# A change to a kernel

A Trainium2 kernel in raw Bass. Each change is traced through the code before it is run; then its result is given, and at the end why.

## The inputs

From the reference program:

~~~python
D_MODEL = 1024
BATCH = 1
SEQ = 1024
DEPTH = 2
DEC_BATCH = 8
DEC_SEQ = 1
PAST_LEN = 1024
PAGE_SIZE = 128
N_MIXERS = 2
N_ATTN_LAYERS = (DEPTH + N_MIXERS - 1) // N_MIXERS
N_RET_LAYERS = DEPTH // N_MIXERS
ATTN_HEAD_DIM = 64
ATTN_HEADS = D_MODEL // ATTN_HEAD_DIM
ATTN_KV_HEADS = 4
WINDOW = 128
ROPE_THETA = 10000.0
RET_KEY_DIM = 256
RET_HEADS = D_MODEL // RET_KEY_DIM
RET_VALUE_DIM = 2 * RET_KEY_DIM
RET_CHUNK = 128
D_FF = 256 * ((8 * D_MODEL // 3 + 255) // 256)
CONV_WIDTH = 3
LN_EPS = 1e-5
GN_EPS = 1e-5
DEEPNORM_ALPHA = (2.0 * DEPTH) ** 0.25
DEEPNORM_BETA = (8.0 * DEPTH) ** -0.25
kernel_name = 'swa_sink_retention_convffn_step'
_drawn_inputs = setup_inputs
def setup_inputs(seed: int = 0) -> dict:
    key = jax.random.key(seed)
    ks = jax.random.split(key, 20)
    def nrm(k, shape, scale):
        return jax.random.normal(k, shape, jnp.float32) * scale
    qkv_dim = (ATTN_HEADS + 2 * ATTN_KV_HEADS) * ATTN_HEAD_DIM
    ret_in_dim = 2 * RET_HEADS * RET_KEY_DIM + 2 * RET_HEADS * RET_VALUE_DIM
    return {
        'x_prompt': nrm(ks[0], (BATCH, SEQ, D_MODEL), 1.0),
        'x_sample': nrm(ks[1], (DEC_BATCH, DEC_SEQ, D_MODEL), 1.0),
        'cache_k_win': nrm(ks[2], (N_ATTN_LAYERS, DEC_BATCH, WINDOW, ATTN_KV_HEADS, ATTN_HEAD_DIM), 1.0),
        'cache_v_win': nrm(ks[3], (N_ATTN_LAYERS, DEC_BATCH, WINDOW, ATTN_KV_HEADS, ATTN_HEAD_DIM), 1.0),
        'state_ret': nrm(ks[4], (N_RET_LAYERS, DEC_BATCH, RET_HEADS, RET_KEY_DIM, RET_VALUE_DIM), 0.1),
        'state_conv': nrm(ks[5], (DEPTH, DEC_BATCH, CONV_WIDTH - 1, D_FF), 1.0),
        'attn_w_qkv': nrm(ks[6], (N_ATTN_LAYERS, D_MODEL, qkv_dim), D_MODEL ** -0.5),
        'attn_sinks': nrm(ks[7], (N_ATTN_LAYERS, ATTN_HEADS), 0.5),
        'attn_w_o': nrm(ks[8], (N_ATTN_LAYERS, ATTN_HEADS * ATTN_HEAD_DIM, D_MODEL), DEEPNORM_BETA * (ATTN_HEADS * ATTN_HEAD_DIM) ** -0.5),
        'ret_w_in': nrm(ks[9], (N_RET_LAYERS, D_MODEL, ret_in_dim), D_MODEL ** -0.5),
        'ret_w_o': nrm(ks[10], (N_RET_LAYERS, RET_HEADS * RET_VALUE_DIM, D_MODEL), DEEPNORM_BETA * (RET_HEADS * RET_VALUE_DIM) ** -0.5),
        'ffn_w_in': nrm(ks[11], (DEPTH, D_MODEL, 2 * D_FF), D_MODEL ** -0.5),
        'ffn_conv_w': nrm(ks[12], (DEPTH, CONV_WIDTH, D_FF), CONV_WIDTH ** -0.5),
        'ffn_conv_b': nrm(ks[13], (DEPTH, D_FF), 0.02),
        'ffn_w_out': nrm(ks[14], (DEPTH, D_FF, D_MODEL), DEEPNORM_BETA * D_FF ** -0.5),
        'ln_mix_g': 1.0 + nrm(ks[15], (DEPTH, D_MODEL), 0.02),
        'ln_mix_b': nrm(ks[16], (DEPTH, D_MODEL), 0.02),
        'ln_ffn_g': 1.0 + nrm(ks[17], (DEPTH, D_MODEL), 0.02),
        'ln_ffn_b': nrm(ks[18], (DEPTH, D_MODEL), 0.02),
    }
def setup_inputs(seed=0):
    import zlib
    import numpy as np
    out = dict(_drawn_inputs(seed))
    spreads = {}
    factors = {'attn_sinks': 46.471, 'ffn_conv_b': 8.0}
    for name, (base, spread) in spreads.items():
        noise = np.random.default_rng([zlib.crc32(name.encode()), seed]).standard_normal(out[name].shape)
        drawn = base * np.exp(spread * noise) if base else spread * noise
        out[name] = __import__('jax').numpy.asarray(drawn.astype(out[name].dtype))
    for name, factor in factors.items():
        out[name] = (out[name] * factor).astype(out[name].dtype)
    return out
~~~

## The kernel

This version passes the check below. Parts that the changes do not touch are left out, as marked.

~~~python
import math
import numpy as np
import concourse.bass as bass
from concourse import mybir
from contextlib import ExitStack
F32 = mybir.dt.float32
F32R = mybir.dt.float32r
ALU = mybir.AluOpType
ACT = mybir.ActivationFunctionType
AXX = mybir.AxisListType.X
P = 128
D = 1024
SEQ = 1024
NS = 8
TOK = SEQ + NS
KT = D // P
NCH = 3
CH = TOK // NCH
HD = 64
NG = 4
GH = 4
W = 128
NB = SEQ // W
# ... lines 24 to 34 left out
RAW = 3
# ... lines 36 to 38 left out
TOP = 229312
# ... lines 40 to 73 left out
def slab_table():
    slot, last = [], []
    for g in range(NG):
        for j in range(5):
            slot.append(j)
            last.append(J["qkv", g, NB] if j < 3 else J["ao", g, 23])
    def ffn(L, perm):
# ... lines 81 to 88 left out
        ends += [J["fin", L, 23]] * 4
        for e in ends:
            slot.append(perm[(len(slot) - n0) % 6])
            last.append(e)
# ... lines 93 to 95 left out
    for h in range(RH):
        for j in range(NT):
            slot.append((0, 1, 2, 5, 3, 4)[j % 6] if h == 0 else j % 4)
            last.append(max(J["p", h, j, ch] for ch in range(NCH)))
    o0 = len(slot)
    for h in range(RH):
        for j in range(4):
            slot.append(j)
            q = 2 * KT + 2 * j + 1
            last.append(J["o", h, q] if h < RH - 1 else J["o3", 0, q])
    f1 = len(slot)
    ffn(1, (4, 5, 0, 1, 2, 3))
    return slot, last, f0, r0, o0, f1
SLOT, LAST, S_F0, S_R, S_O, S_F1 = slab_table()
N_SLABS = len(SLOT)
def due_table():
    due, held = [], {}
    for s in range(N_SLABS):
        due.append(max(due[-1] if due else 0, held.get(SLOT[s], 0)))
        held[SLOT[s]] = LAST[s]
# ... lines 116 to 122 stand in the diff
        seen[p] += 1
        on_pool.append(p)
        nth.append(seen[p])
    return on_pool, nth
LO_POOL, LO_NTH = lo_table()
def f_slab(L, t, kind):
    base = S_F0 if L == 0 else S_F1
    n = t // 2
    return base + (2 * t + kind if t < 4 else 8 + 6 * (n - 2) + 2 + 2 * (t % 2) + kind)
def f_down(L, n):
    base = S_F0 if L == 0 else S_F1
    return base + (8 + 6 * n if n < NBLK - 2 else 62 + 2 * (n - NBLK + 2))
def up_index(L, t, ch):
    return L * FT * NCH + (ch * BATCH + t if t < BATCH else t * NCH + ch)
def evac_table():
    ev, adds, pairs, plain = {}, 0, 0, 0
    for key in JOBS:
        kind = key[0]
        if kind in ("ao", "dn", "fin", "o", "o3"):
            adds += 1
            ev[key] = ("yadd", adds)
        elif kind == "up":
            ev[key] = ("a_in" if key[3] == 0 else "gate", up_index(key[1], key[2], key[4]) + 1)
        elif kind == "p":
# ... lines 147 to 153 left out
EV = evac_table()
def last_square(K, ft):
    return K.ab[:, ft // 3, ft % 3 * CH:(ft % 3 + 1) * CH]
def att_bank(g, q):
    if q < 8:
# ... lines 159 to 170 stand in the diff
        elif kind == "up":
            _, L, t, which, ch = key
            b = 2 * t + which if t < BATCH else 3 * which + ch
        elif kind == "dn":
            b = (6, 7, 0, 1)[key[3] % 4]
        elif kind == "fin":
            b = key[2] % 6
        elif kind == "p":
            i = J[key] - J["p", key[1], *ret_jobs(key[1])[0]]
            b = i % 6 if key[1] == 0 and i < 12 else i % 3
        elif kind == "o":
# ... lines 182 to 184 left out
        bank[key] = b
        before[key] = held.get(b)
# ... lines 187 to 216 left out
SEMS = ("w_mean raw_in0 raw_in1 raw_in2 hi_done lo_pool lo_done jobs x_in0 x_in1 x_in2 x_in3 c_in e_in g_in x_hi x_lo yadd "
        "n_sum n_acc n_mean n_half n_cent n_sq n_sum2 n_var n_std n_inv n_scaled n_dx n_px n_x n_hi n_lo y_out "
        "f_in border a_in conv keep silu gate h_hi h_lo f_out "
        "p_in prod rot plain out_r0 out_r1 out_p0 out_p1").split()
ATT_SEMS = ("table_in turn_in cache_in rope_t v_in v_fp qk back t_hi t_lo score shifted small small2 expd "
            "inv probs pt pt_in heads heads_hi heads_lo kv_out win_out s_sc s_scc "
# ... lines 223 to 226 left out
            "s_out oin0 oin1 oin2 oin3 oin4 oin5").split()
def after(eng, sem, value):
# ... lines 229 to 237 stand in the diff
    return slice(2 * CH + part.start, 2 * CH + part.stop), part
def att_before(g, q):
    same = [r for r in range(q) if att_bank(g, r) == att_bank(g, q)]
    return same[-1] if same else None
# ... lines 242 to 247 left out
def build(nc, A):
    ctx = ExitStack()
    with ctx:
        K = Kit()
        K.A = A
        K.S = {n: ctx.enter_context(nc.semaphore(n)) for n in SEMS}
        K.T = {n: ctx.enter_context(nc.semaphore("a_" + n)) for n in ATT_SEMS}
        K.R = {n: ctx.enter_context(nc.semaphore("r_" + n)) for n in RET_SEMS}
        K.bank = [ctx.enter_context(nc.psum_tensor(f"bank{n}", [P, 512], F32)) for n in range(8)]
        def place(at):
            here = [at]
            def sb(name, shape, dt=F32):
                size = 4 * math.prod(shape[1:])
                t = nc.alloc_sbuf_tensor_at(name, shape, dt, offset=here[0], align_bytes=32)
                here[0] += (size + 31) // 32 * 32
# ... lines 263 to 268 stand in the diff
        K.wl = sb("wl", [P, 6, SLAB], F32R)
        K.xh = sb("xh", [P, KT, TOK], F32R)
        K.xl = sb("xl", [P, KT, TOK], F32R)
        K.y = sb("y", [P, KT, TOK])
        K.ident = sb("ident", [P, P])
        K.ones = sb("ones", [P, P])
        K.gbs = sb("gbs", [P, 4, 2, KT])
        K.eps = sb("eps", [P, 1])
        K.warm = sb("warm", [P, 1])
        K.taps = sb("taps", [P, FT * 4])
        K.past = sb("past", [P, FT, 2, NS])
        K.cout = sb("cout", [P, FT * 10])
        sb = place(REGION)
        K.ab = sb("f_ab", [P, 3, 2 + TOK])
        K.cv = sb("f_cv", [P, 3, CH])
        K.hh = sb("f_hh", [P, 2, 2, TOK], F32R)
# ... lines 285 to 291 stand in the diff
        K.a_vs = sb("a_vs", [NS, HD])
        K.a_qk = sb("a_qk", [P, 2, 384])
        K.a_prob = sb("a_prob", [P, 2, GH, 2 * W])
        K.a_st = sb("a_st", [P, 8, GH])
        K.a_pt = sb("a_pt", [P, 2, GH * W])
        K.a_oh = sb("a_oh", [P, 2, TOK], F32R)
        K.a_ol = sb("a_ol", [P, 2, TOK], F32R)
        K.a_sq = sb("a_sq", [HD, 5, NS])
        K.a_kc = sb("a_kc", [HD, NS, W])
        K.a_vc = sb("a_vc", [P, NS, HD])
        K.a_ss = sb("a_ss", [P, 32])
        K.a_new = sb("a_new", [32, NS + 1])
        K.a_of = sb("a_of", [P, 2, NS])
        K.a_sp = sb("a_sp", [32, W + 1])
        K.a_sst = sb("a_sst", [32, 8])
        K.a_spt = sb("a_spt", [P, 32])
        K.a_dg = sb("a_dg", [32, 32])
        K.a_pn = sb("a_pn", [NS, 32])
        K.mask = sb("mask", [P, 3 * W])
        K.sinkb = sb("sinkb", [P, NG * GH])
        K.sinkc = sb("sinkc", [32, NG])
        K.same = sb("same", [32, NS])
        K.a_t1 = sb("a_t1", [P, 2, 320])
        K.a_t2 = sb("a_t2", [P, 2, 320])
        sb("a_gap", [P, 1024])
        K.a_sm = sb("a_sm", [P, GH, 2 * W])
        K.a_qh = sb("a_qh", [P, 256], F32R)
        K.a_ql = sb("a_ql", [P, 256], F32R)
        K.a_kh = sb("a_kh", [P, KR * W], F32R)
        K.a_kl = sb("a_kl", [P, KR * W], F32R)
        K.cosT = sb("cosT", [P, NB + 1, 32])
        K.sinT = sb("sinT", [P, NB + 1, 32])
        sb = place(REGION)
        K.cosR = sb("cosR", [P, TOK])
        K.sinR = sb("sinR", [P, TOK])
        K.prod = sb("p_prod", [P, 4, CH])
        K.rot = sb("p_rot", [P, 2, 2, CH])
        K.plain = sb("p_plain", [P, 2, CH])
        K.obh = sb("r_obh", [P, 4, W], F32R)
        K.obl = sb("r_obl", [P, 4, W], F32R)
        K.ga = sb("r_ga", [P, RV])
        K.ob = K.ga[:, :].rearrange("p (a n) -> p a n", a=4)
        K.xv = sb("r_xv", [NS, RV])
        K.xu = sb("r_xu", [NS, RV])
        K.xo = sb("r_xo", [P, 4, NS])
        K.xoh = sb("r_xoh", [P, 4, NS], F32R)
        K.xol = sb("r_xol", [P, 4, NS], F32R)
        K.xs = sb("r_xs", [P, 2, NT, NS])
        K.st6 = sb("r_st6", [P, 6])
        K.st = sb("r_st", [P, 8])
        K.xst6 = sb("r_xst6", [NS, 6])
        K.xst = sb("r_xst", [NS, 8])
        K.dec = sb("r_dec", [P, 2, W + 5])
        K.state = sb("r_state", [P, 2, RV])
        K.s0 = sb("r_s0", [P, 2, 2, RV])
        K.vb = sb("r_vb", [P, RV])
        K.cxq = sb("r_cxq", [P, 2, 4, W])
        K.cxv = sb("r_cxv", [P, 4, W])
        K.cxg = sb("r_cxg", [P, 2, 4, W])
        K.kdh = sb("r_kdh", [P, RK], F32R)
        K.kdl = sb("r_kdl", [P, RK], F32R)
        K.inn = sb("r_inn", [P, W])
        K.ih = sb("r_ih", [P, W], F32R)
        K.il = sb("r_il", [P, W], F32R)
        K.qm = sb("r_qm", [P, 2, NS, NS])
        K.k16 = sb("r_k16", [P, 2, NS])
        K.m8 = sb("r_m8", [P, NS, NS])
        sb = place(BASE + 4 * SLAB * (RAW + 4))
        K.sh = sb("r_sh", [P, 2, RV], F32R)
        K.vh = sb("r_vh", [P, RV], F32R)
        K.qkh = sb("r_qkh", [P, 2, W], F32R)
        sb = place(BASE + 4 * SLAB * (RAW + 6 + 4))
        K.sl = sb("r_sl", [P, 2, RV], F32R)
        K.vl = sb("r_vl", [P, RV], F32R)
        K.qkl = sb("r_qkl", [P, 2, W], F32R)
# ... lines 367 to 382 left out
def wait_slab(eng, S, s):
    eng.wait_ge(S["lo_pool"] if LO_POOL[s] else S["lo_done"], LO_NTH[s])
# ... lines 385 to 391 left out
def tensor_engine(pe, K):
    S, T, R, bank = K.S, K.T, K.R, K.bank
    wh, wl, xh, xl, ident = K.wh, K.wl, K.xh, K.xl, K.ident
# ... lines 395 to 417 left out
    def mean(u):
        b = bank[ln_bank(u)[0]]
        pe.wait_ge(S["n_sum"], u + 1)
        if u == 0:
            pe.wait_ge(K.T["table_in"], 80)
        after(pe, S["n_cent"], u)
        pe.matmul(b[:, 0:CH], K.ones[:, :], K.ms[:, :], start=True, stop=True).then_inc(S["n_mean"], 1)
# ... lines 425 to 431 left out
    def last_var():
        b = bank[ln_bank(11)[0]]
        pe.wait_ge(S["n_cent"], 12)
# ... lines 435 to 440 left out
    def attention(g):
        last = g == NG - 1
# ... lines 443 to 446 left out
        def project(b):
# ... lines 448 to 456 left out
            if last and b == NB:
                pe.wait_ge(S["yadd"], 24 * g + 3)
# ... lines 459 to 480 left out
        def scores(b):
# ... lines 482 to 485 left out
            if b >= 1:
                pe.wait_ge(T["shifted"], GH * (NB * g + b))
# ... lines 488 to 500 left out
        def turn_probs(b):
# ... lines 502 to 504 left out
            for t in range(0 if b else 1, 2):
                for h in range(GH):
                    for half in range(2):
                        r, at = slice(HD * half, HD * half + HD), HD * (GH * t + h)
                        mm = pe.transpose(bank[5 + half][:, at:at + HD], K.a_prob[r, b % 2, h, t * W:(t + 1) * W], ident[r, r])
            mm.then_inc(T["pt"], 1)
        def values(b):
# ... lines 512 to 517 stand in the diff
                    mm = pe.matmul(bank[7][HD * odd:HD * odd + HD, 0:2 * W], K.a_v[:, (b - t if own_first(b) else b - 1 + t) % VR, :],
                                   K.a_pt[:, t, :].rearrange("p (j h n) -> p j h n", j=2, h=2)[:, :, odd, :],
                                   start=(t == first), stop=(t == 1))
            mm.then_inc(T["heads"], 1)
        def sample_scores():
            pe.wait_ge(T["t_lo"], (2 * NB + 1) * (g + 1))
# ... lines 524 to 531 stand in the diff
            pe.matmul(bank[2][0:32, W:W + 1], ident[0:32, 0:32], K.a_new[:, NS:NS + 1], start=True, stop=True)\
                .then_inc(T["s_tr"], 1)
        def sample_turn_probs():
# ... lines 535 to 539 left out
            pe.matmul(bank[6][0:NS, 0:32], K.same[:, :], K.a_dg[:, :], start=True, stop=True).then_inc(T["s_pt"], 1)
# ... lines 541 to 546 left out
        def down(q0, q1):
            for q in range(q0, q1):
                ch, ft = divmod(q, KT)
                if q == 0:
                    wait_slab(pe, S, 5 * g + 3)
                    wait_slab(pe, S, 5 * g + 4)
                if ft == 0:
                    pe.wait_ge(T["heads_lo"], NB * g + min(NB, ((ch + 1) * CH - 1) // W + 1))
                if q == 2 * KT:
# ... lines 556 to 563 stand in the diff
                c, f = columns(ch), slice(ft * P, (ft + 1) * P)
                accumulate(pe, out, [(wh[:, 3 + k, f], wl[:, 3 + k, f], K.a_oh[:, k, c], K.a_ol[:, k, c]) for k in range(2)])\
                    .then_inc(S["jobs"], 1)
        for t in range(NB + 1):
            project(t)
            if t >= 2:
# ... lines 570 to 575 stand in the diff
                values(t - 4)
            if t >= 3:
                turn_probs(t - 3)
            if last and t == NB - 1:
                down(0, 4)
        if last:
            down(6, 8)
            turn(NB)
            values(NB - 3)
# ... lines 585 to 596 stand in the diff
            values(NB - 1)
# ... lines 598 to 606 stand in the diff
        values(NB - 3)
        scores(NB - 1)
        turn_probs(NB - 2)
        down(4, 8)
# ... lines 611 to 613 left out
        sample_turn()
        down(8, 12)
        values(NB - 1)
        sample_turn_probs()
        down(12, 14)
        sample_values()
        down(14, 24)
# ... lines 621 to 625 left out
    def ffn_batch(L, u):
        tiles = [(t, kind) for t in range(BATCH) for kind in range(2)]
        n_halved = 3 if L == 0 else 0
        for half in range(2):
            pe.wait_ge(S["n_lo"], 2 * u + half + 1)
            for t, kind in tiles[:n_halved]:
                if half == 0:
                    wait_slab(pe, S, f_slab(L, t, kind))
# ... lines 634 to 646 stand in the diff
        for ch in range(1, NCH):
            pe.wait_ge(S["n_lo"], 2 * (u + ch) + 2)
            for t, kind in tiles:
                ffn_up(L, t, kind, ch)
    def ffn_tile(L, t, u=None):
        for kind in range(2):
            for ch in range(NCH):
                ffn_up(L, t, kind, ch)
            if u is not None and (t == FT - 2 or kind == 0):
                mean(u + 2 * (t - FT + 2) + kind)
    def ffn_down(L, n):
# ... lines 658 to 660 left out
        pe.wait_ge(S["h_lo"], max(up_index(L, t, NCH - 1) for t in (2 * n, 2 * n + 1)) + 1)
        for q in range(24):
            key = ("dn", L, n, q)
            ft, ch = divmod(q, NCH)
            free(key)
            c, f = columns(ch), slice(ft * P, (ft + 1) * P)
            accumulate(pe, bank[BANK[key]][:, 0:CH],
                       [(wh[:, SLOT[s + k], f], wl[:, SLOT[s + k], f], K.hh[:, n % 2, k, c], K.hl[:, n % 2, k, c])
                        for k in range(2)]).then_inc(S["jobs"], 1)
    def ffn_last(L, q):
        ch, ft = divmod(q, KT)
        n = NBLK - 2
        key = ("fin", L, q)
# ... lines 674 to 681 left out
        accumulate(pe, bank[BANK[key]][:, 0:CH],
                   [(wh[:, SLOT[s + k], f], wl[:, SLOT[s + k], f], K.hh[:, (n + k // 2) % 2, k % 2, c],
                     K.hl[:, (n + k // 2) % 2, k % 2, c]) for k in range(4)]).then_inc(S["jobs"], 1)
    def last_chunks(job, u):
# ... lines 686 to 718 left out
    def ret_project(h, j, ch):
        if ch == 0:
            wait_slab(pe, S, S_R + NT * h + j)
        up_job(("p", h, j, ch), S_R + NT * h + j, ch)
    def ret_batch(u):
        for n, (j, ch) in enumerate(ret_jobs(0)):
            if n < 15 and j == 0:
                if ch == 0:
                    wait_slab(pe, S, S_R)
# ... lines 728 to 757 left out
        for key in jobs:
# ... lines 759 to 819 left out
        for half in range(2):
# ... lines 821 to 857 left out
    for g in range(NG):
# ... lines 859 to 865 left out
def scalar_engine(act, K):
    A, S, T, R, bank = K.A, K.S, K.T, K.R, K.bank
    xh, y = K.xh, K.y
    split = [0]
    def split_hi(s):
        act.wait_ge(S[f"raw_in{s % RAW}"], 16 * (s // RAW) + 16)
# ... lines 872 to 884 stand in the diff
            split_hi(s)
        split[0] += n
    def split_upto(job, end=N_SLABS):
        while split[0] < end and DUE[split[0]] <= job:
# ... lines 889 to 898 stand in the diff
        b = bank[ln_bank(u)[1]]
        act.wait_ge(S["n_var"], u + 1)
        act.activation(b[:, 0:CH], b[:, 0:CH], ACT.Sqrt, bias=K.eps[:, 0:1]).then_inc(S["n_std"], 1)
    def normal(u, half, n0=0, n1=4):
        c, L = columns(u % NCH), u // NCH
        act.wait_ge(S["n_scaled"], 2 * u + half + 1)
        for k in range(4 * half + n0, 4 * half + n1):
            a = act.activation(y[:, k, c], y[:, k, c], ACT.Identity, bias=K.gbs[:, L, 1, k:k + 1], scale=K.gbs[:, L, 0, k:k + 1])
# ... lines 907 to 911 left out
    def tile_square(ft):
        act.wait_ge(S["yadd"], EV["fin", 1, 2 * KT + ft][1])
        if ft == 0:
            act.wait_ge(S["keep"], 2 * FT)
            act.wait_ge(S["conv"], 6 * FT * NCH)
        act.activation(last_square(K, ft), y[:, ft, columns(2)], ACT.Square).then_inc(S["n_sq"], 1)
    def last_root():
        b = bank[ln_bank(11)[0]]
        act.wait_ge(S["n_var"], 12)
        act.activation(b[:, 0:CH], b[:, 0:CH], ACT.Sqrt, bias=K.eps[:, 0:1]).then_inc(S["n_std"], 1)
    def last_normal(half):
        c, _ = last_columns(half)
        for k in range(LAST_SPLIT[0] if half else KT):
            if k % 4 == 0:
                act.wait_ge(S["n_scaled"], 23 + 2 * half + k // 4)
            a = act.activation(y[:, k, c], y[:, k, c], ACT.Identity, bias=K.gbs[:, LN_1FFN, 1, k:k + 1],
# ... lines 928 to 933 left out
    def attention(g):
        last = g == NG - 1
        def v_in(b):
            act.wait_ge(S["jobs"], J["qkv", g, b])
# ... lines 938 to 952 left out
        def exps(b):
# ... lines 954 to 957 left out
            for h in range(GH):
                act.activation(K.a_prob[:, b % 2, h, k0:], K.a_sm[:, h, k0:], ACT.Exp, bias=K.a_st[:, 2, h:h + 1],
                               accum_out=K.a_st[:, 4, h:h + 1])
            act.activation(K.a_st[:, 5, :], K.a_st[:, 3, :], ACT.Exp).then_inc(T["expd"], 1)
        def pt_in(b):
# ... lines 963 to 965 left out
            for half in range(2):
                turned = K.a_pt[:, first:, :].rearrange("p t (h a n) -> p t h a n", h=GH, a=2)[:, :, :, half, :]
                a = act.activation(turned, bank[5 + half][:, GH * HD * first:].rearrange("p (t h n) -> p t h n", h=GH, n=HD),
                                   ACT.Copy)
            a.then_inc(T["pt_in"], 1)
        def heads_hi(b):
            act.wait_ge(T["heads"], NB * g + b + 1)
            if b == 0 and g:
                act.wait_ge(S["jobs"], J["ao", g - 1, 23])
# ... lines 975 to 979 left out
        for t in range(NB + 2):
# ... lines 981 to 984 left out
            if g == 0 and t == 4:
# ... lines 986 to 991 stand in the diff
                pt_in(t - 3)
            if t >= 2:
                exps(t - 2)
            if t >= 3 and not (last and t == NB + 1):
# ... lines 996 to 1002 left out
        def sample_exp():
            act.wait_ge(T["s_mx"], 3 * g + 3)
            act.activation(K.a_sp[:, :], bank[2][0:32, 0:W + 1], ACT.Exp, bias=K.a_sst[:, 2:3], scale=HD ** -0.5,
                           accum_out=K.a_sst[:, 4:5])
# ... lines 1007 to 1013 stand in the diff
            act.wait_ge(S["g_in"], 64)
# ... lines 1015 to 1021 left out
        else:
# ... lines 1023 to 1029 left out
            act.wait_ge(S["jobs"], J["ao", g, 23])
# ... lines 1031 to 1049 left out
    def ffn(L, u):
        if L == 0:
            act.wait_ge(T["kv_out"], 64 * NG)
# ... lines 1053 to 1109 left out
        key = ("p", h, j, ch)
# ... lines 1111 to 1208 left out
        for key in jobs:
            if key[0] == "p":
                project(*key[1:])
    def period(i):
# ... lines 1213 to 1247 left out
        if h == RH - 1 and live:
            split_upto(J[FILL[i][3][-1]], S_F1)
        fill(FILL[i][4])
        if FILL[i][4]:
            split_upto(J[FILL[i][4][-1]], S_F1)
        if i == NI + 1:
            split_upto(J[FILL[i][3][-1]], S_F1 + 2)
# ... lines 1255 to 1259 left out
    for g in range(NG):
        attention(g)
    squares(1)
# ... lines 1263 to 1285 left out
def vector_engine(dve, K):
    S, T, R, bank = K.S, K.T, K.R, K.bank
    xh, xl, y, ident = K.xh, K.xl, K.y, K.ident
# ... lines 1289 to 1296 stand in the diff
        dve.tensor_tensor(K.wl[:, SLOT[s], :], K.raw[:, s % RAW, :], K.wh[:, SLOT[s], :].bitcast(F32), ALU.subtract)\
           .then_inc(S["lo_done"], 1)
    def split_upto(job, end=N_SLABS):
        while split[0] < end and DUE[split[0]] <= job:
            if not LO_POOL[split[0]]:
                split_lo(split[0])
            split[0] += 1
    def add(key):
        kind = key[0]
        if kind in ("ao", "fin", "o", "o3"):
            ch, ft = divmod(key[-1], KT)
        else:
            ft, ch = divmod(key[-1], NCH)
        b = att_bank(*key[1:]) if kind == "ao" else BANK[key]
        t = y[:, ft, columns(ch)]
        dve.wait_ge(S["jobs"], J[key])
        if kind == "ao" and key[1] == 0 or kind == "dn" and key[2] == 0 or kind == "o" and key[1] == 0:
            dve.scalar_tensor_tensor(t, t, ALPHA, bank[b][:, 0:CH], ALU.mult, ALU.add).then_inc(S["yadd"], 1)
        else:
            dve.tensor_tensor(t, bank[b][:, 0:CH], t, ALU.add).then_inc(S["yadd"], 1)
    def every(t):
        return t.rearrange("p (a n) -> p a n", a=1).to_broadcast([P, KT, CH])
    def centre(u):
        c = columns(u % NCH)
        dve.wait_ge(S["n_mean"], u + 1)
        dve.tensor_tensor(y[:, :, c], y[:, :, c], every(bank[ln_bank(u)[0]][:, 0:CH]), ALU.subtract).then_inc(S["n_cent"], 1)
    def sum2(u):
        sq = K.sq
        dve.wait_ge(S["n_sq"], u + 1)
        dve.tensor_tensor(sq[:, 0:4, :], sq[:, 0:4, :], sq[:, 4:8, :], ALU.add).then_inc(S["n_half"], 1)
        dve.wait_ge(S["n_half"], u + 1)
        dve.tensor_tensor(sq[:, 0:2, :], sq[:, 0:2, :], sq[:, 2:4, :], ALU.add).then_inc(S["n_sum2"], 1)
# ... lines 1329 to 1332 left out
    def scale(u, halves=range(2)):
        b, c = bank[ln_bank(u)[1]], columns(u % NCH)
        dve.wait_ge(S["n_inv"], u + 1)
        for half in halves:
            k = slice(4 * half, 4 * half + 4)
            dve.tensor_tensor(y[:, k, c], y[:, k, c], b[:, 0:CH].rearrange("p (a n) -> p a n", a=1).to_broadcast([P, 4, CH]),
                              ALU.mult).then_inc(S["n_scaled"], 1)
    def normal_lo(u, halves=range(2)):
        c = columns(u % NCH)
        for half in halves:
# ... lines 1343 to 1349 left out
    def attention(g):
        last = g == NG - 1
        def rope(b):
# ... lines 1353 to 1365 left out
            dve.scalar_tensor_tensor(a2[:, :, 0, :], src[:, :, 1, :], -1.0, sn.to_broadcast([m, 5, 32]),
                                     ALU.mult, ALU.mult).then_inc(T["rope_t"], 1)
        def t_lo(b):
# ... lines 1369 to 1374 left out
            else:
                dve.wait_ge(T["back"], (NB + 1) * (g + 1))
                dve.tensor_copy(K.a_sq[:, :, :], bank[2][0:HD, 0:5 * NS].rearrange("p (a n) -> p a n", a=5))\
                   .then_inc(T["t_lo"], 1)
        def shift(b):
            dve.wait_ge(T["score"], NB * g + b + 1)
            if (g, b) == (0, 0):
                dve.wait_ge(T["table_in"], 16 * 5)
            after(dve, T["expd"], NB * g + b)
            k0 = 0 if b else W
            m0 = W if own_first(b) else 0
            st = K.a_st
            for h in range(GH):
                dve.tensor_tensor_reduce(out=K.a_sm[:, h, k0:], in0=bank[3 + h % 2][:, (h // 2) * 256 + k0:(h // 2) * 256 + 256],
                                         in1=K.mask[:, m0 + k0:m0 + 2 * W], scale=HD ** -0.5, scalar=LN_BIG, op0=ALU.add,
                                         op1=ALU.max, accum_out=st[:, 0, h:h + 1]).then_inc(T["shifted"], 1)
            dve.wait_ge(T["shifted"], GH * (NB * g + b + 1))
            sk = K.sinkb[:, g * GH:(g + 1) * GH]
            dve.tensor_tensor(st[:, 1, :], st[:, 0, :], sk, ALU.max).then_inc(T["small"], 1)
            dve.wait_ge(T["small"], 3 * (NB * g + b) + 1)
            dve.tensor_scalar(st[:, 2, :], st[:, 1, :], -1.0, None, ALU.mult).then_inc(T["small"], 1)
            dve.tensor_tensor(st[:, 3, :], sk, st[:, 1, :], ALU.subtract).then_inc(T["small"], 1)
# ... lines 1397 to 1402 left out
        def heads_lo(b):
# ... lines 1404 to 1408 left out
                                      K.a_oh[r, :, b * W:(b + 1) * W].bitcast(F32), ALU.subtract)
# ... lines 1410 to 1417 stand in the diff
            sst, skc = K.a_sst, K.sinkc[:, g:g + 1]
            dve.wait_ge(T["s_tr"], g + 1)
            dve.reduce_max(sst[:, 0:1], bank[2][0:32, 0:W + 1], AXX).then_inc(T["dchain"], 1)
            dve.wait_ge(T["dchain"], 4 * g + 1)
            dve.tensor_scalar(sst[:, 1:2], sst[:, 0:1], HD ** -0.5, skc, ALU.mult, ALU.max).then_inc(T["s_mx"], 1)
            dve.wait_ge(T["s_mx"], 3 * g + 1)
            dve.tensor_scalar(sst[:, 2:3], sst[:, 1:2], -1.0, None, ALU.mult).then_inc(T["s_mx"], 1)
            dve.tensor_tensor(sst[:, 3:4], skc, sst[:, 1:2], ALU.subtract).then_inc(T["s_mx"], 1)
        def sample_probs():
# ... lines 1427 to 1432 left out
            dve.tensor_scalar(K.a_sp[:, :], K.a_sp[:, :], sst[:, 7:8], None, ALU.mult).then_inc(T["dchain"], 1)
            dve.wait_ge(T["dchain"], 4 * g + 4)
            dve.tensor_scalar(K.a_dg[:, :], ident[0:32, 0:32], K.a_sp[:, W:W + 1], None, ALU.mult).then_inc(T["s_p"], 1)
        def sample_probs_copy():
            dve.wait_ge(T["s_pt"], g + 1)
            dve.tensor_copy(K.a_spt[:, :], bank[5][:, 0:32]).then_inc(T["s_ptc"], 1)
            dve.tensor_copy(K.a_pn[:, :], bank[6][0:NS, 0:32]).then_inc(T["s_ptc"], 1)
# ... lines 1440 to 1449 left out
                                bank[2][0:HD, 0:32].rearrange("p (j h b) -> p h j b", j=2, h=2)[:, h, :, :]).then_inc(T["s_of"], 1)
# ... lines 1451 to 1456 stand in the diff
            rope(t)
            if t >= 2:
                shift(t - 2)
            if t >= 1:
                t_lo(t - 1)
            if g == 0 and t < 2:
# ... lines 1463 to 1468 stand in the diff
                heads_lo(t - 4)
            if last and t == NB - 1:
                add_y(0, 4)
        if last:
# ... lines 1473 to 1492 stand in the diff
            sample_heads()
            sample_heads_split()
            scale(0, (1,))
            add_y(16, 18)
# ... lines 1497 to 1505 stand in the diff
        add_y(0, 2)
        inverse(NB - 2)
        add_y(2, 4)
        heads_lo(NB - 3)
        shift(NB - 1)
        add_y(4, 6)
        inverse(NB - 1)
        add_y(6, 8)
        sample_copy()
        heads_lo(NB - 2)
        sample_shift()
        add_y(8, 10)
        sample_probs()
        add_y(10, 12)
# ... lines 1520 to 1527 stand in the diff
        a, v = K.ab[:, t % 3, :], K.cv[:, cv_of(t, ch), :]
        c0, m = ch * CH, CH if ch < NCH - 1 else CH - NS
# ... lines 1530 to 1535 left out
        x = dve.tensor_scalar(v[:, 0:m], a[:, c0:c0 + m], tap(0), tap(3), ALU.mult, ALU.add)
        if m < CH:
            x = dve.tensor_scalar(v[:, m:CH], K.past[:, t, 0, :], tap(0), tap(3), ALU.mult, ALU.add)
        x.then_inc(S["conv"], 1)
        dve.wait_ge(S["conv"], 3 * i + 1)
        x = dve.scalar_tensor_tensor(v[:, 0:m], a[:, c0 + 1:c0 + 1 + m], tap(1), v[:, 0:m], ALU.mult, ALU.add)
        if m < CH:
            x = dve.scalar_tensor_tensor(v[:, m:CH], K.past[:, t, 1, :], tap(1), v[:, m:CH], ALU.mult, ALU.add)
        x.then_inc(S["conv"], 1)
        dve.wait_ge(S["conv"], 3 * i + 2)
        dve.scalar_tensor_tensor(v[:, :], a[:, c0 + 2:c0 + 2 + CH], tap(2), v[:, :], ALU.mult, ALU.add).then_inc(S["conv"], 1)
        if ch == NCH - 1:
            dve.tensor_copy(K.cout[:, 10 * t:10 * t + 10], a[:, SEQ:TOK + 2]).then_inc(S["keep"], 1)
    def gate(L, t, ch):
# ... lines 1550 to 1553 left out
        dve.tensor_tensor(v, v, bank[BANK["up", L, t, 1, ch]][:, 0:CH], ALU.mult).then_inc(S["gate"], 1)
    def ffn_tile(L, t):
# ... lines 1556 to 1559 left out
        if L == 1 and t >= FT - 2:
            centre(9 + 2 * (t - FT + 2))
        for ch in range(NCH):
            gate(L, t, ch)
        if L == 1 and t == FT - 2:
            centre(10)
        if t % 2 == 0:
            split_upto(J["up", L, t, 1, 2])
    def ffn(L, u):
# ... lines 1569 to 1575 stand in the diff
        gate(L, 0, 0)
        conv(L, 1, 0)
# ... lines 1578 to 1605 left out
        for ft in range(KT):
            add(("fin", L, ft))
            if ft == 3:
                split_upto(J["up", L, FT - 1, 1, 2])
        if L == 0:
            last_chunks(lambda q: ("fin", L, q), u + 3)
# ... lines 1612 to 1634 left out
    def rotate(n):
# ... lines 1636 to 1640 left out
        for m, (x, t) in enumerate(((even, K.cosR), (odd, K.sinR), (odd, K.cosR), (even, K.sinR))):
            dve.tensor_tensor(K.prod[:, m, :], x, t[:, c], ALU.mult).then_inc(S["prod"], 1)
# ... lines 1643 to 1668 left out
    def rows(i):
# ... lines 1670 to 1675 left out
        dve.scalar_tensor_tensor(K.kdl[:, :], bank[4][:, 0:RK], K.dec[:, h % 2, W:W + 1], K.kdh[:, :].bitcast(F32),
                                 ALU.mult, ALU.subtract).then_inc(R["k_lo"], 1)
    def decayed(i):
        dve.wait_ge(R["inner"], i + 1)
        dve.tensor_tensor(K.inn[:, :], bank[4][:, 2 * W:3 * W], K.dec[:, i // NB % 2, 0:W], ALU.mult).then_inc(R["inn"], 1)
# ... lines 1681 to 1689 left out
    def update(i, j):
# ... lines 1691 to 1693 left out
        if n:
            dve.scalar_tensor_tensor(K.state[:, j, :], K.state[:, j, :], K.dec[:, h % 2, W + 3:W + 4], bank[5][:, :],
                                     ALU.mult, ALU.add).then_inc(R["state"], 1)
# ... lines 1697 to 1699 left out
    def outer(i):
        dve.wait_ge(R["decay"], i + 1)
        dve.wait_ge(R["vb"], 16 * i + 16)
        for j in range(2):
            dve.scalar_tensor_tensor(K.s0[:, i % 2, j, :], K.vb[:, :], K.k16[:, j, i % NB:i % NB + 1], K.s0[:, i % 2, j, :],
                                     ALU.mult, ALU.add).then_inc(R["outer"], 1)
    def masks(h):
# ... lines 1707 to 1712 left out
        dve.tensor_scalar(K.k16[:, :, :], K.xs[:, h % 2, 2:4, :], RK ** -0.5, None, ALU.mult).then_inc(R["masks"], 1)
        dve.wait_ge(R["masks"], h + 1)
    def norm(i):
# ... lines 1716 to 1721 left out
        dve.tensor_scalar(K.st[:, 2:3], K.st[:, 1:2], d[:, W + 1:W + 2], EPS, ALU.mult, ALU.add).then_inc(R["small"], 1)
    def norm_rest(i):
# ... lines 1724 to 1727 left out
        dve.tensor_scalar(K.st[:, 5:6], K.st[:, 4:5], d[:, W + 2:W + 3], None, ALU.mult).then_inc(R["small"], 1)
# ... lines 1729 to 1731 left out
        dve.tensor_scalar(K.ga[:, :], bank[6][:, :], K.st[:, 0:1], K.st[:, 5:6], ALU.subtract, ALU.mult).then_inc(R["ga"], 1)
# ... lines 1733 to 1754 left out
    def sample_gated(h):
# ... lines 1756 to 1758 left out
        dve.tensor_tensor(K.xo[:, :, :], bank[3][:, 0:4 * NS].rearrange("p (a n) -> p a n", a=4), K.xs[:, h % 2, 8:12, :],
                          ALU.mult).then_inc(R["xo"], 1)
# ... lines 1761 to 1764 left out
        for key in jobs:
# ... lines 1766 to 1826 left out
    def fin(n0, n1):
# ... lines 1828 to 1844 left out
    for half in range(2):
# ... lines 1846 to 1850 left out
        for k in (slice(0, 4), slice(4, 8)):
            dve.tensor_tensor(y[:, k, c], y[:, k, c], r.rearrange("p (a n) -> p a n", a=1).to_broadcast([P, 4, CH // 2]),
                              ALU.mult).then_inc(S["n_scaled"], 1)
    c = last_columns(1)[0]
    dve.wait_ge(S["n_scaled"], 26)
    for k in range(*LAST_SPLIT):
        x = dve.tensor_scalar(y[:, k, c], y[:, k, c], K.gbs[:, LN_1FFN, 0, k:k + 1], K.gbs[:, LN_1FFN, 1, k:k + 1],
                              ALU.mult, ALU.add)
    x.then_inc(S["n_dx"], 1)
def pool_engine(pool, K):
    S, T, R = K.S, K.T, K.R
    def split_lo(s):
        pool.wait_ge(S["hi_done"], s + 1)
        pool.tensor_tensor(K.wl[:, SLOT[s], :], K.raw[:, s % RAW, :], K.wh[:, SLOT[s], :].bitcast(F32), ALU.subtract)\
            .then_inc(S["lo_pool"], 1)
    def attention(g):
        def key(q):
            return "ao", g, q
# ... lines 1869 to 1880 left out
        def probs(b):
            pool.wait_ge(T["inv"], NB * g + b + 1)
            k0 = 0 if b else W
            pool.tensor_tensor(K.a_prob[:, b % 2, :, k0:], K.a_prob[:, b % 2, :, k0:],
                               K.a_st[:, 7, :].rearrange("p (h a) -> p h a", a=1).to_broadcast([P, GH, 2 * W - k0]),
# ... lines 1886 to 1913 stand in the diff
            i = (KT - 1) * (u + ch) + ft
            pool.wait_ge(S["yadd"], EV[key(KT * ch + ft)][1])
            if ft == 1:
                after(pool, S["n_mean"], u + ch)
                x = pool.tensor_tensor(K.ms[:, :], K.y[:, 0, c], K.y[:, 1, c], ALU.add)
            else:
                pool.wait_ge(S["n_acc"], i - 1)
                x = pool.tensor_tensor(K.ms[:, :], K.ms[:, :], K.y[:, ft, c], ALU.add)
            x.then_inc(S["n_acc"], 1)
            if ft == KT - 1:
                pool.wait_ge(S["n_acc"], i)
                pool.sem_inc(S["n_sum"], 1)
    def all_sums(key, u):
        for ch in range(NCH):
            sums(key, u, ch, 1, KT)
# ... lines 1929 to 1933 left out
    def border(L):
        pool.wait_ge(S["n_lo"], 12 * L + 2)
        if L == 0:
            pool.wait_ge(T["kv_out"], 64 * NG)
        pool.memset(K.ab[:, :, 0:2], 0.0).then_inc(S["border"], 1)
    def ffn(L):
        for ch in range(NCH):
            for t in range(BATCH):
                h_lo(L, t, ch)
        for t in range(BATCH, FT):
            if L == 1 and t == FT - 2:
                all_sums(lambda q: ("dn", 1, NBLK - 3, q % KT * NCH + q // KT), 9)
            for ch in range(NCH):
# ... lines 1947 to 1954 left out
        for key in jobs:
# ... lines 1956 to 2018 left out
def sync_engine(sp, K):
    A, S, T, R = K.A, K.S, K.T, K.R
    loaded = [0]
    def slabs_to(n):
        for s in range(loaded[0], min(n, N_SLABS)):
            if s >= RAW:
                wait_slab(sp, S, s - RAW)
            sp.dma_start(K.raw[:, s % RAW, :], A["w"][s]).then_inc(S[f"raw_in{s % RAW}"], 16)
# ... lines 2027 to 2030 left out
    def ffn_rows_out(L):
        sp.wait_ge(S["keep"], FT * (L + 1))
        sp.wait_ge(S["conv"], 3 * FT * NCH * (L + 1))
# ... lines 2034 to 2036 left out
    def caches(g):
        after(sp, T["s_o"], g)
        kcg = A["kcache"][g]
        sp.dma_start(K.a_kc[:, :, :], kcg).then_inc(T["cache_in"], 16)
# ... lines 2041 to 2174 left out
    sp.wait_ge(S["h_lo"], FT * NCH)
# ... lines 2176 to 2194 left out
    for half in range(2):
        sp.wait_ge(S["n_x"], 19 + half)
        y_out(slice(4 * half, 4 * half + 4), columns(0))
    for half in range(2):
# ... lines 2199 to 2209 left out
def tables():
    f = np.float32
    pos = np.concatenate([np.arange(SEQ), np.full(NS, SEQ)]).astype(f)
    half = HD // 2
# ... lines 2214 to 2237 left out
    return {
# ... lines 2239 to 2241 left out
        "same": np.tile(eye, (GH, 1)),
        "m8": np.repeat(eye[None], P, axis=0),
    }
def kernel(**inputs):
# ... lines 2246 to 2250 left out
    qkv, wo = a["attn_w_qkv"][0], a["attn_w_o"][0]
# ... lines 2252 to 2325 left out
~~~

## The check

Each version is built for the chip and then run in the instruction-level simulator with its race detector on. The run must end, and the outputs must be finite and agree with the reference within bounds. A version can fail by a data race, a semaphore race, a deadlock, NaN or inf, wrong values, a read of memory that it has not written, or a refusal by the build. The simulator fills memory that was never written with NaN and refuses most reads of bytes that still belong to an earlier tile.

## Change 1, to the kernel above

~~~diff
--- before.py
+++ after.py
@@ -116,7 +116,7 @@
     return due
 DUE = due_table()
 def lo_table():
-    mine = set(range(5, 26)) | {S_R + j for j in range(2, 6)} | {S_F1 + j for j in range(2, 6)}
+    mine = set(range(5, 18)) | set(range(20, 26)) | {S_R + j for j in range(2, 6)} | {S_F1 + j for j in range(2, 6)}
     on_pool, nth, seen = [], [], [0, 0]
     for s in range(N_SLABS):
         p = s in mine
@@ -159,12 +159,12 @@
         return q % 2
     if g < NG - 1:
         return (0, 1, 3, 4)[q % 4]
-    return 5 if q == 23 else (0, 1, 3)[(q - 8) % 3]
+    return q % 2 if q < 12 else {22: 5, 23: 2}.get(q, (3, 0, 1)[q % 3])
 def bank_table():
     bank, before, held = {}, {}, {}
     for n, key in enumerate(JOBS):
         kind = key[0]
-        if kind == "qkv" or (kind == "ao" and key[1:] < (NG - 1, 8)):
+        if kind == "qkv" or (kind == "ao" and key[1:] < (NG - 1, 12)):
             continue
         if kind == "ao":
             b = att_bank(key[1], key[2])
@@ -229,9 +229,12 @@
     if value > 0:
         eng.wait_ge(sem, value)
 def ln_bank(u):
-    return (3, 4) if u == 0 else (6, 7)
+    return (7, 4) if u == 0 else (7, 7) if u < 3 else (6, 7)
 LAST_SPLIT = (3, 5)
 S_LAST = N_SLABS - 4
+S_AO = 5 * NG - 2
+def row_means(s):
+    return s - S_LAST + 2 if s >= S_LAST else s - S_AO if S_AO <= s < S_AO + 2 else None
 SUM_TILES = 6
 def last_columns(half):
     part = slice(half * CH // 2, (half + 1) * CH // 2)
@@ -263,6 +266,7 @@
                 assert here[0] <= TOP, (name, here[0])
                 return t
             return sb
+        K.wm = nc.alloc_sbuf_tensor_at("row_means", [P, 6], F32, offset=TOP, align_bytes=32)
         sb = place(BASE)
         K.raw = sb("raw", [P, RAW, SLAB])
         K.wh = sb("wh", [P, 6, SLAB], F32R)
@@ -285,7 +289,6 @@
         K.hl = sb("f_hl", [P, 2, 2, TOK], F32R)
         K.ms = sb("n_ms", [P, CH])
         K.sq = sb("n_sq", [P, KT, CH])
-        K.wm = sb("f_wm", [P, 4])
         sb = place(REGION)
         K.a_v = sb("a_v", [P, VR, HD])
         K.a_vf = sb("a_vf", [P, HD])
@@ -512,6 +515,8 @@
             pe.wait_ge(T["pt_in"], NB * g + b + 1)
             if b >= 1:
                 pe.wait_ge(T["heads_lo"], NB * g + b)
+            elif last:
+                pe.wait_ge(S["n_cent"], 3)
             first = 0 if b else 1
             for t in range(first, 2):
                 for odd in range(2):
@@ -524,8 +529,8 @@
             pe.wait_ge(T["shifted"], GH * NB * (g + 1))
             pe.wait_ge(T["cache_in"], 32 * (g + 1))
             for b in range(NS):
-                pe.matmul(bank[4][:, b:32:NS], K.a_kc[:, b, :], K.a_sq[:, 0:4, b], start=True, stop=True)
-            pe.matmul(bank[4][0:32, 32:32 + NS], K.a_sq[:, 0:4, :], K.a_sq[:, 4, :], start=True, stop=True).then_inc(T["s_sc"], 1)
+                pe.matmul(bank[3][:, b:32:NS], K.a_kc[:, b, :], K.a_sq[:, 0:4, b], start=True, stop=True)
+            pe.matmul(bank[3][0:32, 32:32 + NS], K.a_sq[:, 0:4, :], K.a_sq[:, 4, :], start=True, stop=True).then_inc(T["s_sc"], 1)
         def sample_turn():
             pe.wait_ge(T["s_scc"], 3 * g + 3)
             pe.transpose(bank[2][0:32, 0:W], K.a_ss[:, :], ident[:, :])
@@ -556,8 +561,8 @@
                     pe.wait_ge(T["s_ol"], g + 1)
                 if last and q in (0, 1, 4):
                     pe.wait_ge(T["rope_t"], (NB + 1) * g + (NB + 1 if q == 4 else NB - 1 + q))
-                if last and q == 10:
-                    pe.wait_ge(S["n_cent"], 1)
+                if last and q == 12:
+                    pe.wait_ge(T["s_scc"], 3 * g + 3)
                 if att_before(g, q) is not None:
                     pe.wait_ge(S["yadd"], 24 * g + att_before(g, q) + 1)
                 out = bank[att_bank(g, q)][:, 0:CH]
@@ -570,6 +575,8 @@
                 scores(t - 2)
             if t >= 1:
                 turn(t - 1)
+            if last and 1 <= t <= 3:
+                mean(t - 1)
             if last and t == NB:
                 down(4, 6)
             if t >= 4:
@@ -585,12 +592,10 @@
             scores(NB - 1)
             turn_probs(NB - 2)
             down(8, 10)
-            pe.wait_ge(T["shifted"], GH * NB * (g + 1))
-            mean(0)
             sample_scores()
             values(NB - 2)
+            sample_turn()
             down(10, 12)
-            sample_turn()
             var(0)
             turn_probs(NB - 1)
             down(12, 14)
@@ -598,9 +603,7 @@
             sample_turn_probs()
             down(14, 16)
             sample_values()
-            down(16, 20)
-            mean(1)
-            down(20, 24)
+            down(16, 24)
             return
         turn(NB)
         down(0, 4)
@@ -634,13 +637,11 @@
                 up_half(("up", L, t, kind, 0), f_slab(L, t, kind), 0, half)
                 if half == 0 and (t, kind) == (0, 1):
                     var(u + 1)
-                if half == 1 and (t, kind) == (0, 0):
-                    mean(u + 2)
         for t, kind in tiles[n_halved:]:
             ffn_up(L, t, kind, 0)
             if (t, kind) == (0, 0):
                 var(u + 1)
-            if (t, kind) == (0, 1):
+            if (t, kind) == (0, 1) and L == 1:
                 mean(u + 2)
             if (t, kind) == (2, 1):
                 var(u + 2)
@@ -872,13 +873,17 @@
         after(act, S["jobs"], DUE[s])
         if s == S_F1:
             act.wait_ge(R["out_"], NI)
-        if s < S_LAST:
+        n = row_means(s)
+        if n is None:
             act.activation(K.wh[:, SLOT[s], :], K.raw[:, s % RAW, :], ACT.Copy).then_inc(S["hi_done"], 1)
             return
-        n = s - S_LAST
+        if n < 2:
+            act.wait_ge(S["w_mean"], 2 * n + 2)
+            act.activation(K.wh[:, SLOT[s], :], K.raw[:, s % RAW, :], ACT.Identity, bias=K.wm[:, n:n + 1]).then_inc(S["hi_done"], 1)
+            return
         act.activation(K.sq[:, :, :].rearrange("p a n -> p (a n)")[:, 0:SLAB], K.raw[:, s % RAW, :], ACT.Identity, scale=-1.0 / D,
                        accum_out=K.wm[:, n:n + 1]).then_inc(S["w_mean"], 1)
-        act.wait_ge(S["w_mean"], n + 1)
+        act.wait_ge(S["w_mean"], n + 3)
         act.activation(K.wh[:, SLOT[s], :], K.raw[:, s % RAW, :], ACT.Identity, bias=K.wm[:, n:n + 1]).then_inc(S["hi_done"], 1)
     def split_next(n):
         for s in range(split[0], split[0] + n):
@@ -889,10 +894,11 @@
             split_next(1)
     def squares(u):
         c = columns(u % NCH)
-        if u < 9:
+        if 3 <= u < 9:
             act.wait_ge(S["n_cent"], u + 1)
         else:
-            act.wait_ge(S["yadd"], EV["fin", 1, KT * (u % NCH) + KT - 1][1])
+            job = KT * (u % NCH) + KT - 1
+            act.wait_ge(S["yadd"], EV[("ao", NG - 1, job) if u < 3 else ("fin", 1, job)][1])
         after(act, S["n_var"], u)
         act.activation(K.sq[:, :, :], y[:, :, c], ACT.Square).then_inc(S["n_sq"], 1)
     def root(u):
@@ -986,6 +992,8 @@
                 split_next(2)
             if t >= 1:
                 t_hi(t - 1)
+            if last and t == NB + 1:
+                squares(0)
             if t >= 4:
                 heads_hi(t - 4)
             if last and t == NB + 1:
@@ -1007,7 +1015,6 @@
             act.activation(K.a_sst[:, 5:6], K.a_sst[:, 3:4], ACT.Exp).then_inc(T["s_ex"], 1)
         if last:
             act.wait_ge(T["expd"], NB * (g + 1))
-            squares(0)
             heads_hi(NB - 2)
             sample_exp()
             act.activation(K.warm[:, :], K.eps[:, :], ACT.Sqrt)
@@ -1289,8 +1296,8 @@
     split = [0]
     def split_lo(s):
         dve.wait_ge(S["hi_done"], s + 1)
-        if s >= S_LAST:
-            n = s - S_LAST
+        n = row_means(s)
+        if n is not None:
             dve.scalar_tensor_tensor(K.wl[:, SLOT[s], :], K.raw[:, s % RAW, :], K.wm[:, n:n + 1],
                                      K.wh[:, SLOT[s], :].bitcast(F32), ALU.add, ALU.subtract).then_inc(S["lo_done"], 1)
             return
@@ -1410,8 +1417,8 @@
             a.then_inc(T["heads_lo"], 1)
         def sample_copy():
             dve.wait_ge(T["s_sc"], g + 1)
-            dve.tensor_copy(K.a_ss[:, :], bank[4][:, 0:32]).then_inc(T["s_scc"], 1)
-            dve.tensor_tensor(K.a_new[:, 0:NS], bank[4][0:32, 32:32 + NS], K.same[:, :], ALU.mult).then_inc(T["s_scc"], 1)
+            dve.tensor_copy(K.a_ss[:, :], bank[3][:, 0:32]).then_inc(T["s_scc"], 1)
+            dve.tensor_tensor(K.a_new[:, 0:NS], bank[3][0:32, 32:32 + NS], K.same[:, :], ALU.mult).then_inc(T["s_scc"], 1)
             dve.wait_ge(T["s_scc"], 3 * g + 2)
             dve.reduce_sum(K.a_new[:, NS:NS + 1], K.a_new[:, 0:NS], AXX).then_inc(T["s_scc"], 1)
         def sample_shift():
@@ -1451,6 +1458,12 @@
         def add_y(q0, q1):
             for q in range(q0, q1):
                 add(("ao", g, q))
+        def weight_mean(s):
+            n = row_means(s)
+            dve.wait_ge(S[f"raw_in{s % RAW}"], 16 * (s // RAW) + 16)
+            dve.reduce_sum(K.wm[:, n:n + 1], K.raw[:, s % RAW, :], AXX).then_inc(S["w_mean"], 1)
+            dve.wait_ge(S["w_mean"], 2 * n + 1)
+            dve.tensor_scalar(K.wm[:, n:n + 1], K.wm[:, n:n + 1], -1.0 / D, None, ALU.mult).then_inc(S["w_mean"], 1)
         for t in range(NB + 1):
             if t >= 3:
                 inverse(t - 3)
@@ -1463,6 +1476,10 @@
                 x_lo(2 + t)
             if g == 0 and t in (4, 5):
                 split_lo(t - 1)
+            if last and t in (1, 2):
+                split_lo(S_AO + t - 1)
+            if last and 2 <= t <= 4:
+                centre(t - 2)
             if last and t == NB:
                 add_y(4, 6)
             if t >= 4:
@@ -1473,20 +1490,19 @@
             inverse(NB - 2)
             add_y(6, 8)
             t_lo(NB)
+            shift(NB - 1)
             heads_lo(NB - 3)
-            shift(NB - 1)
-            centre(0)
+            sum2(0)
+            sample_copy()
             inverse(NB - 1)
+            sample_shift()
             add_y(8, 10)
-            sample_copy()
-            sample_shift()
-            sum2(0)
-            add_y(10, 12)
             heads_lo(NB - 2)
             sample_probs()
+            add_y(10, 12)
             inverse_root(0)
+            sample_probs_copy()
             add_y(12, 13)
-            sample_probs_copy()
             scale(0, (0,))
             heads_lo(NB - 1)
             add_y(13, 16)
@@ -1497,9 +1513,7 @@
             normal_lo(0, (0,))
             add_y(18, 20)
             normal_lo(0, (1,))
-            add_y(20, 22)
-            centre(1)
-            add_y(22, 24)
+            add_y(20, 24)
             sum2(1)
             return
         t_lo(NB)
@@ -1520,8 +1534,12 @@
         heads_lo(NB - 1)
         sample_probs_copy()
         add_y(12, 14)
+        if g == NG - 2:
+            weight_mean(S_AO)
         sample_heads()
         sample_heads_split()
+        if g == NG - 2:
+            weight_mean(S_AO + 1)
         add_y(14, 24)
     def conv(L, t, ch):
         n, i = L * FT + t, up_index(L, t, ch)
@@ -1569,7 +1587,8 @@
         dve.wait_ge(S["f_in"], 32 * (L + 1))
         inverse_root(u + 1)
         scale(u + 1)
-        centre(u + 2)
+        if L == 1:
+            centre(u + 2)
         normal_lo(u + 1)
         conv(L, 0, 0)
         sum2(u + 2)
@@ -1886,28 +1905,21 @@
                                ALU.mult).then_inc(T["probs"], 1)
         for t in range(NB + 3):
             if t >= 3:
-                if t == NB + 1 and g == NG - 1:
-                    sums(key, 0, 0, 4, 6)
-                if t == NB + 2 and g == NG - 1:
-                    sums(key, 0, 0, 6, KT)
                 probs(t - 3)
             if t <= NB:
                 add_rope(t)
-            if t == NB and g == NG - 1:
-                sums(key, 0, 0, 1, 4)
+            if t < NCH and g == NG - 1:
+                sums(lambda q: ("ao", NG - 2, q), 0, t, 1, KT)
         if g < NG - 1:
             for s in range(5 * g + 5, 5 * g + 10):
-                split_lo(s)
+                if LO_POOL[s]:
+                    split_lo(s)
         else:
-            sums(key, 0, 1, 1, 4)
             split_lo(20)
             split_lo(21)
-            sums(key, 0, 1, 4, KT)
             pool.wait_ge(S["n_lo"], 2)
-            split_lo(22)
-            split_lo(23)
-            sums(key, 0, 2, 1, KT)
-            split_lo(24)
+            for s in range(22, 25):
+                split_lo(s)
     def sums(key, u, ch, f0, f1):
         c = columns(ch)
         for ft in range(f0, f1):
~~~

### Trace

**Step 1. Hunks in order.**
- `lo_table`: slabs 18 and 19 leave Pool for DVE, moving from `lo_pool` to `lo_done`.
- `att_bank`: last group, q 8 to 11 use banks 0/1; from q 12 the cycle is 3, 0, 1; q 22 uses 5 and q 23 uses 2. `bank_table` skips q < 12.
- `ln_bank`: u 0 is (7, 4), u 1 and 2 are (7, 7). New `S_AO` = 18 and `row_means`.
- `K.wm` moves to `TOP`, six columns.
- `values`: block 0 of the last group waits `n_cent` 3.
- Sample scores move from bank 4 to bank 3; `down` gets a `s_scc` wait at q 12.
- PE means 0 to 2 move to t = 1 to 3; later mean calls and one `shifted` wait go.
- ACT: new bias split for slabs 18/19; `squares(u<3)` waits `yadd` instead of `n_cent`; `squares(0)` moves into the loop at t = NB + 1.
- DVE: `weight_mean`, slab splits, early `centre`, a reordered tail.
- Pool: sums of group 2's adds run at t = 0 to 2 of the last group.

**Step 2. Row-mean algebra.** Are the early means the right ones? Slabs 18 and 19 are `S_AO` and `S_AO + 1`, the two output-weight slabs of group 3 (`5 * g + 3`, `5 * g + 4`). ACT writes `wh` from raw plus `K.wm`, which holds minus the row mean, and DVE writes the remainder with the same bias. Group 3 therefore adds a contribution of zero mean over the 1024 outputs. A mean taken after `("ao", 2, ...)` is the mean of the final y. The algebra holds.

**Step 3. `w_mean` counts and place.** `weight_mean(18)` raises it to 1, waits `2*0+1`, then raises it to 2; slab 19 makes 3 and 4. ACT waits `2 * n + 2`, that is 2 and 4. `S_LAST` gives n = 2, and its increment makes 5, with wait `n + 3` = 5. The counts agree. Space: 229312 + 24 = 229336, below 224 KiB = 229376, and 229312 is a multiple of 32.

**Step 4. Slab order on DVE.** `weight_mean(18)` waits `raw_in0` at 16*6+16 = 112, so slab 15's low part must be done first; Pool does that after its group-2 loop. ACT's high split of slab 15 is in left-out lines, as is the place that sets DVE's `split[0]` past the early slabs. Neither is settled by the printed text.

**Step 5. Does the early mean chain deadlock?**
- Pool t = 0 sums chunk 0. PE t = 1 runs `mean(0)`.
- Pool t = 1 waits `n_mean` 1 through `after(pool, S["n_mean"], u + ch)`, which that matmul gives.
- PE t = 2 `mean(1)` needs `n_cent` 1. DVE t = 2 runs `rope(2)`, `shift(0)`, `t_lo(1)`, then `centre(0)`; their PE inputs (project 2, scores 0, turn 1) precede `mean(1)`.
- PE t = 3 has the same shape.
- PE t = 4 `values(0)` waits `n_cent` 3. DVE reaches `centre(2)` at t = 4 after `t_lo(3)`, fed by turn 3, which PE issues before `values(0)`.

No cycle appears in the printed lines.

**Step 6. Bank 7.** `mean(0)` writes bank 7 after group 2's last head block. PE already waited `heads_lo` at `NB * g + NB` for chunk 2 of group 2, so the earlier readers are done. `values(0)` waits for the third centring, which closes the other side.

**Step 7. Banks 3 and 4.** `sample_scores` keeps `pe.wait_ge(T["shifted"], GH * NB * (g + 1))`, so the score readers of bank 3 are finished. q 12 enters bank 3 after `s_scc` 3g + 3, past both copies. `var(0)` on bank 4 follows that `shifted` wait in PE order.

**Step 8. Where do `ms` and `sq` lie?** Both sit in the region shared with attention. Bytes from `REGION`:
- `f_ab` 12416, `f_cv` 4128, `f_hh` 16512, `f_hl` 16512: `n_ms` is 49568 to 50944 and `n_sq` is 50944 to 61952. Removing `f_wm`, which came after them, moves neither.
- On the attention side, with V = 256 * VR, the tensors through `a_t2` end at V + 46816, `a_gap` ends at V + 50912, and `a_sm` is V + 50912 to V + 55008. `a_qh` and the rest follow.

VR is in left-out lines. For a small ring (up to 10) `n_ms` lies inside `a_gap`, so Pool's early sums are harmless. `n_sq` overlaps `a_sm` for any VR up to 43.

**Step 9. Is `squares(0)` ordered against `a_sm`?** Before, `squares(0)` stood after `act.wait_ge(T["expd"], NB * (g + 1))`: every exponential had read `a_sm`, and the last `shift` had long written it. Now ACT at t = 9 runs `t_hi(8)`, `squares(0)`, `heads_hi(5)`, `pt_in(6)`, `exps(7)`. `squares(0)` writes all of `K.sq` and waits `yadd` for `("ao", 3, 7)`, plus a no-op `after`.

DVE issues `add_y(6, 8)`, `t_lo(NB)`, then `shift(NB - 1)`. That shift comes after the very increment ACT waits for, so the squares cannot be ordered behind it.

Could the shift be ordered behind the squares? Its waits are `score` 8g + 8 and `after(dve, T["expd"], NB * g + b)` with b = 7. That `expd` comes from `exps(6)`, issued at ACT t = 8, before the squares. `scores(7)` sits on PE after `turn(NB)` and `values(5)`. `values(5)` needs `pt_in(5)` from ACT t = 8 and `heads_lo` up to block 4. No printed wait needs anything ACT issues after `squares(0)`; `scores` has left-out waits, but its operand from ACT is `t_hi(8)` at the latest, again ahead of the squares. `n_sq` is first awaited on DVE by `sum2(0)`, after the shift.

So ACT's write of `K.sq` and DVE's `tensor_tensor_reduce` into `K.a_sm[:, h, k0:]` touch the same bytes unordered. As the Trainium skill says in its overview, engines run independently and only semaphores order them.

**Step 10. Would any timing save it?** If the squares land first, `shift(7)` overwrites part of `sq` before `sum2(0)` reads it. If the shift lands first, `exps(7)` reads squares instead of scores. Both orders lose data. `scores(7)` also reads `a_qh` and the key tiles beside `a_sm`, with the same missing order.

**Step 11. Weighing.** The counters, banks, algebra and early chain hold as far as printed. The overlap of `n_sq` with `a_sm`, once guarded by the `expd` wait that `squares(0)` no longer follows, is unordered on every schedule. The race detector should meet it before the resulting wrong values reach the comparison. The forecast is a data race.

Verdict before the run: it fails with a data race (chance of passing: 6 in 100).

### Result

The version failed with a data race.

~~~text
RaceCondition: Single-core race (core 0)
WRITE(n_sq_69) without proper synchronization with prior op READ(a_qh_98) which is PE instruction #2464, but this WRITE is only synchronized with PE instructions through #2457.
Prior Instruction I-4006 :  PE Matmult out=[dt.float32@bank3_set:[[512, 128], [1, 256]]] in=[dt.float32r@a_kl_101_set:[[384, 64], [1, 256]], dt.float32r@a_qh_98_set:[[256, 64], [1, 128]]] start_tensor_calc=False stop_tensor_calc=False tile_size=(64, 128) tile_position=(0, 0) 
Current Instruction I-22048 : ACT Activation wait:S[yadd]>=80 out=[dt.float32@n_sq_69_set:[[2752, 128], [1, 2752]]] in=[dt.float32@y_55_set:[[8256, 128], [1032, 8], [1, 344]], 0, 1, 0] func=ActivationFunctionType.Square  update:S[n_sq]++1
~~~

## Trying a fix

Step 9 found this fault. I-22048, the ACT Square writing `n_sq` after yadd 80, lacks an order behind PE #2464, a bank3 scores matmul reading `a_qh` and `a_kl`; PE is covered only through #2457. Returning `squares(0)` behind the `expd` wait covers score, shift and exponential alike.

~~~diff
--- before.py
+++ after.py
@@ -993,6 +993,4 @@
             if t >= 1:
                 t_hi(t - 1)
-            if last and t == NB + 1:
-                squares(0)
             if t >= 4:
                 heads_hi(t - 4)
@@ -1016,4 +1014,5 @@
         if last:
             act.wait_ge(T["expd"], NB * (g + 1))
+            squares(0)
             heads_hi(NB - 2)
             sample_exp()
~~~

The `expd` count of 32 follows `exps(7)`, hence `shift(7)` and `scores(7)`, so the whole overlap is free. No cycle appears: DVE issues `shift(7)` and `heads_lo(5)` before `sum2(0)` waits for the squares, and neither needs them. Counts and space stay unchanged. The main risk is a later fault hidden so far, such as DVE's left-out `split[0]` start splitting slabs 18 and 19 twice. A pass is likelier than not. Chance of passing: 75 in 100.

The patched version passed the check.

The pass confirms that the cover from `expd` closes the race and that the check finds no second fault behind it; the patched version was not run on a chip. The try took it that `exps(7)` waits for `shift(7)`; that wait is not in the printed lines of `exps`, and the pass bears it out. It cures the fault and keeps the early means, the `weight_mean` calls and the bank moves. It gives up the early `squares(0)`, which no longer stands before `heads_hi(5)`, `pt_in(6)` and `exps(7)` on ACT. The feared double split of slabs 18 and 19, a guess at left-out lines, did not show.

## Why change 1 failed

The deciding rule comes from the Trainium skill's overview page and the code's layout: engines run independently, so a write to bytes that two tensors share is safe only where waits order it behind every earlier access by another engine. Before the change, `act.wait_ge(T["expd"], NB * (g + 1))` stood ahead of `squares(0)` and gave that cover. The `yadd` wait does not: PE issues the job of `("ao", 3, 7)` in `down(6, 8)`, ahead of `scores(NB - 1)`.

A chip would be open to harm: squares landing first would replace queries before the scores read them. Not run.

The trace in hindsight. Steps 9 and 10 decided it and hold. Step 8's byte sums recount: `n_sq` 50944 to 61952, `a_sm` V + 50912 to V + 55008, overlap up to VR 43. Step 9 put `a_sm` against DVE's `shift` first, while the report names the PE read that step 10 gives as a further case. Both come from the same missing wait.

Step 5 leaves `split_lo(S_AO + 1)` out of what DVE runs at t = 2 before `centre(0)`. Step 8's overlap leans on VR, left out, and step 10's "key tiles" on VR and KR; the report confirms the overlap with `a_qh`. Step 4 was left open on unseen lines. The patched version, which keeps the early means, `weight_mean` and the bank moves, shows no deadlock and no bank race in the simulator.

To carry over. When a write to a buffer that shares bytes with another phase's tiles is moved ahead of a wait, list every engine's last access to those bytes and check that the remaining wait covers each, on PE as well as on the vector side.
